# A change to a kernel

A Trainium2 kernel in raw Bass. Each change is traced through the code before it is run; then its result is given, and at the end why.

## The inputs

From the reference program:

~~~python
D_MODEL = 1024
BATCH = 1
SEQ = 1024
DEPTH = 1
DEC_BATCH = 8
DEC_SEQ = 8
PAST_LEN = 1024
PAGE_SIZE = 128
C_CONV = D_MODEL // 2
HEAD_DIM = 64
N_HEADS = D_MODEL // (2 * HEAD_DIM)
N_KV_HEADS = N_HEADS // 2
GROUP = N_HEADS // N_KV_HEADS
N_IDX_HEADS = 16
IDX_DIM = 64
TOPK_MAX = 256
Q_BLOCK = 128
CONV_WIDTH = 31
ROPE_THETA = 500000.0
ROPE_FRACTION = 4
D_MIX = C_CONV + N_HEADS * HEAD_DIM
D_FF = -(-(8 * D_MODEL) // (3 * 256)) * 256
IN_SPLIT_SIZES = (C_CONV, C_CONV, N_HEADS * HEAD_DIM, N_KV_HEADS * HEAD_DIM,
                  N_KV_HEADS * HEAD_DIM, N_IDX_HEADS * IDX_DIM, IDX_DIM)
D_IN = sum(IN_SPLIT_SIZES) + N_IDX_HEADS
kernel_name = 'hymba_conformer_dsa_decoder_step'
_drawn_inputs = setup_inputs
def setup_inputs(seed: int = 0) -> dict:
    key = jax.random.key(seed)
    ks = jax.random.split(key, 24)
    f32 = jnp.float32
    n_pages = PAST_LEN // PAGE_SIZE
    n_used = DEC_BATCH * n_pages
    n_pool = n_used + n_used // 4
    def nrm(k, shape, scale=1.0):
        return jax.random.normal(k, shape, f32) * scale
    page_table = jax.random.permutation(ks[0], n_pool)[:n_used].reshape(DEC_BATCH, n_pages).astype(jnp.int32)
    return {
        'x_prompt': nrm(ks[1], (BATCH, SEQ, D_MODEL)),
        'x_sample': nrm(ks[2], (DEC_BATCH, DEC_SEQ, D_MODEL)),
        'cache_k': nrm(ks[3], (DEPTH, n_pool, PAGE_SIZE, N_KV_HEADS, HEAD_DIM)),
        'cache_v': nrm(ks[4], (DEPTH, n_pool, PAGE_SIZE, N_KV_HEADS, HEAD_DIM)),
        'cache_idx_k': nrm(ks[5], (DEPTH, n_pool, PAGE_SIZE, IDX_DIM)),
        'state_conv': nrm(ks[6], (DEPTH, DEC_BATCH, CONV_WIDTH - 1, C_CONV), 0.5),
        'page_table': page_table,
        'attn_norm_g': 1.0 + nrm(ks[7], (DEPTH, D_MODEL), 0.1),
        'w_in': nrm(ks[8], (DEPTH, D_MODEL, D_IN), D_MODEL ** -0.5),
        'q_norm_g': 1.0 + nrm(ks[9], (DEPTH, HEAD_DIM), 0.1),
        'k_norm_g': 1.0 + nrm(ks[10], (DEPTH, HEAD_DIM), 0.1),
        'conv_dw_w': nrm(ks[11], (DEPTH, CONV_WIDTH, C_CONV), CONV_WIDTH ** -0.5),
        'conv_dw_b': nrm(ks[12], (DEPTH, C_CONV), 0.01),
        'conv_ln_g': 1.0 + nrm(ks[13], (DEPTH, C_CONV), 0.1),
        'conv_ln_b': nrm(ks[14], (DEPTH, C_CONV), 0.01),
        'w_out': nrm(ks[15], (DEPTH, D_MIX, D_MODEL), D_MIX ** -0.5),
        'ffn_norm_g': 1.0 + nrm(ks[16], (DEPTH, D_MODEL), 0.1),
        'w_gate': nrm(ks[17], (DEPTH, D_MODEL, D_FF), D_MODEL ** -0.5),
        'w_up': nrm(ks[18], (DEPTH, D_MODEL, D_FF), D_MODEL ** -0.5),
        'w_down': nrm(ks[19], (DEPTH, D_FF, D_MODEL), D_FF ** -0.5),
    }
def setup_inputs(seed=0):
    import zlib
    import numpy as np
    out = dict(_drawn_inputs(seed))
    spreads = {}
    factors = {'q_norm_g': 5.734, 'conv_dw_b': 6.399, 'conv_ln_b': 8.0}
    for name, (base, spread) in spreads.items():
        noise = np.random.default_rng([zlib.crc32(name.encode()), seed]).standard_normal(out[name].shape)
        drawn = base * np.exp(spread * noise) if base else spread * noise
        out[name] = __import__('jax').numpy.asarray(drawn.astype(out[name].dtype))
    for name, factor in factors.items():
        out[name] = (out[name] * factor).astype(out[name].dtype)
    return out
~~~

## The kernel

This version passes the check below. Parts that the changes do not touch are left out, as marked.

~~~python
from contextlib import ExitStack
import numpy as np
import concourse.bass as bass
from concourse import mybir
F32 = mybir.dt.float32
F32R = mybir.dt.float32r
BF16 = mybir.dt.bfloat16
I32 = mybir.dt.int32
ALU = mybir.AluOpType
ACT = mybir.ActivationFunctionType
AX_X = mybir.AxisListType.X
P = 128
D = 1024
S = 1024
NS, TS = 8, 8
PAST, PAGE = 1024, 128
NPG = PAST // PAGE
C = 512
NH, NKV, HD = 8, 4, 64
# ... lines 20 to 23 left out
KT = D // P
CT = C // P
SR = NS * TS
ROWS = S + SR
NT = S // P + 1
SAMPLE = NT - 1
# ... lines 30 to 32 left out
U_VAL, U_GATE, Q_AT, KV_AT = 0, C, 2 * C, 2 * C + NH * HD
# ... lines 34 to 39 left out
RMS_EPS, LN_EPS = 1e-6, 1e-5
RAW, SLOTS = 2, 6
N_KIW, N_QI, N_KV, N_Q, N_U, N_OUT, N_FFN = 0, 1, 9, 13, 17, 25, 33
FG = F // P // 2
BLOCKS = [(0, 384), (384, 768), (768, ROWS)]
ALL = [SAMPLE] + list(range(S // P))
SEL = [SAMPLE] + list(range(FIRST, S // P))
CHUNKS = [ALL, SEL, SEL, ALL, ALL, ALL, ALL]
BASE = [sum(len(c) for c in CHUNKS[:i]) for i in range(8)]
# ... lines 49 to 54 stand in the diff
def cols_of(t):
    return slice(t * P, t * P + rows_of(t))
def acc_at(t):
    return sum((j + 1) * P for j in range(FIRST, t))
def dve_parts(n):
    return max(0, n + 1 - 4 * NH)
def mask_at(t):
    return sum((j + 1) * P for j in range(t))
K_ID, K_TRI, K_COS, K_SIN = 0, P, 2 * P, 2 * P + NT * 16
# ... lines 64 to 69 left out
K_CB = K_CW + CT * W
K_LG = K_CB + CT
K_LB = K_LG + CT
K_IOTA = K_LB + CT
K_FEW = K_IOTA + 8
K_END = K_FEW + NSEL + 1
def shape_constants():
    f = np.zeros((P, K_END), np.float32)
    f[:, K_ID:K_ID + P] = np.eye(P)
    after = np.arange(P)[None, :] > np.arange(P)[:, None]
# ... lines 80 to 84 left out
    pos[:SR, SAMPLE] = PAST + np.arange(SR) % TS
# ... lines 86 to 102 left out
def decoder_program(nc, A, O):
    ctx = ExitStack()
    with ctx:
# ... lines 106 to 109 left out
        hi_t = sb("hi_t", [P, KT, ROWS], F32R)
        lo_t = sb("lo_t", [P, KT, ROWS], F32R)
# ... lines 112 to 115 left out
        kf = sb("kf", [P, K_END])
# ... lines 117 to 126 left out
        ones = sb("ones", [P, P])
# ... lines 128 to 130 left out
        lnr = sb("lnr", [P, NT])
# ... lines 132 to 189 left out
        ysq = at_w("ysq", 38912, [P, CT, 384])
        lnd = at_w("lnd", 45056, [P, 3, P])
# ... lines 192 to 196 left out
        v_new = at("v_new", 0, [TS, NS, NKV * HD])
# ... lines 198 to 210 left out
        ps = ctx.enter_context(nc.psum_tensor("ps", [P, 8, 512], F32))
# ... lines 212 to 214 left out
        consts_made = sem("consts_made")
# ... lines 216 to 273 left out
        conv_done = sem("conv_done")
        mean_mm = sem("mean_mm")
        yc_ready = sem("yc_ready")
        ysq_ready = sem("ysq_ready")
        var_mm = sem("var_mm")
        lnv_ready = sem("lnv_ready")
        lnr_ready = sem("lnr_ready")
        lnd_ready = sem("lnd_ready")
        lnb_mm = sem("lnb_mm")
        yn_ready = sem("yn_ready")
        silu_done = sem("silu_done")
        mixc_hi = sem("mixc_hi")
        mixc_lo = sem("mixc_lo")
        q_in = [sem(f"q_in{i}") for i in range(2)]
        qt_ps = sem("qt_ps")
        qt_ready = sem("qt_ready")
        qk_done = sem("qk_done")
        sm_done = sem("sm_done")
# ... lines 292 to 298 left out
        ot_ps = sem("ot_ps")
        mixa_hi = sem("mixa_hi")
        mixa_lo = sem("mixa_lo")
        sk_in = [sem(f"sk_in{i}") for i in range(2)]
        sv_in = [sem(f"sv_in{i}") for i in range(2)]
        vn_in = sem("vn_in")
# ... lines 305 to 331 left out
        ident = kf[:, K_ID:K_ID + P]
# ... lines 333 to 342 left out
        def _(sp):
# ... lines 344 to 357 left out
            def load_unit(n):
# ... lines 359 to 363 left out
                elif N_U <= n < N_OUT:
# ... lines 365 to 368 left out
            def load_x(o):
# ... lines 370 to 372 left out
                src = A["x_sample"] if t == SAMPLE else A["x_prompt"][cols_of(t), :]
                sp.dma_start(xin[0:rows_of(t), o % 3, :], src).then_inc(x_in[o % 3], 16)
# ... lines 375 to 378 left out
            sp.dma_start(kf[:, :], A["kf"]).then_inc(consts_in, 16)
# ... lines 380 to 385 left out
            sp.dma_start(O["conv_sample"][:, 0:PU - TS, :], A["state"][:, TS:PU, :]).then_inc(cst_out, 16)
# ... lines 387 to 410 left out
            for i in range(NT):
                if i >= 2:
                    sp.wait_ge(qt_ps, i - 1)
                r = rows_of(i)
# ... lines 415 to 428 left out
                    pg = sp.value_load(pages[0:1, b * NPG + j:b * NPG + j + 1], min_val=0,
                                       max_val=ck.shape[0] - 1)
                    sp.dma_start(v_b[b % 2][:, j, :],
                                 A["cache_v"][bass.ds(pg, 1)].rearrange("o s c -> s (o c)")
                                 ).then_inc(sv_in[b % 2], 16)
# ... lines 434 to 446 stand in the diff
                load_unit(25 + b)
                load_unit(26 + b)
                load_values(b)
                load_values(b + 1)
            sp.wait_ge(mixs_lo, 1)
            sp.wait_ge(mixs_hi, 1)
            sp.dma_start(x1[:, 0:SAMPLE, :], A["x_prompt"].rearrange("(t p) d -> p t d", p=P)).then_inc(x1_in, 16)
            sp.dma_start(x1[0:SR, SAMPLE, :], A["x_sample"]).then_inc(x1_in, 16)
# ... lines 455 to 467 left out
            for o in range(NT):
                t = ALL[o]
                sp.wait_ge(y_added, 1 + 2 * NT * (FG - 1) + 2 * o + 2)
                dst = O["y_sample"] if t == SAMPLE else O["y_prompt"][cols_of(t), :]
                sp.dma_start(dst, x1[0:rows_of(t), t, :]).then_inc(stores, 16)
            sp.wait_ge(stores, 16 * (6 + NT))
        @block.gpsimd
        def _(pool):
            pool.memset(half_neg[:, :], -0.5).then_inc(pool_step, 1)
            pool.memset(w_all[:, :, :], 0.0).then_inc(consts_made, 1)
            pool.memset(ones[:, :], 1.0 / C).then_inc(consts_made, 1)
# ... lines 479 to 488 left out
            def split(n):
# ... lines 490 to 495 left out
                pool.tensor_tensor(w_lo[:, n % SLOTS, 0:w], w_raw[:, n % RAW, 0:w],
                                   w_hi[:, n % SLOTS, 0:w].bitcast(F32), ALU.subtract).then_inc(split_lo, 1)
            def row_rs(q, r, width_):
                pool.wait_ge(ms_ready, q + 1)
                pool.tensor_scalar(rs[0:r, q:q + 1], ms[0:r, q:q + 1], 1.0 / width_, RMS_EPS,
                                   ALU.mult, ALU.add).then_inc(pool_step, 1)
# ... lines 502 to 504 left out
            def key_inverses():
                pool.wait_ge(head_ms, 1)
                m = SAMPLE * NKV
                pool.tensor_tensor(hk[:, 1, 0:m], hk[:, 0, 0:m], half_neg[:, 0:m], ALU.pow)
                pool.tensor_tensor(hk[0:SR, 1, m:], hk[0:SR, 0, m:], half_neg[0:SR, 0:NKV], ALU.pow).then_inc(head_rs, 1)
            def query_inverses(o):
                r = rows_of(ALL[o])
# ... lines 512 to 514 left out
            for o in range(NT):
                row_rs(o, rows_of(ALL[o]), D)
# ... lines 517 to 527 left out
            for k in range(len(BLOCKS)):
                pool.wait_ge(lnv_ready, k + 1)
                pool.tensor_tensor(lnr[:, 3 * k:3 * k + 3], lnr[:, 3 * k:3 * k + 3], half_neg[:, 0:3],
                                   ALU.pow).then_inc(lnr_ready, 1)
            pool.wait_ge(mixc_lo, len(BLOCKS))
# ... lines 533 to 535 left out
            for o in range(NT):
                row_rs(NT + o, rows_of(ALL[o]), D)
            for j in range(6):
                split(N_FFN + j)
            with pool.Fori(0, FG - 1) as g:
                for j in range(6):
# ... lines 542 to 546 left out
                    elif j == 4:
# ... lines 548 to 553 left out
                    pool.tensor_tensor(w_lo[:, slot, :], w_raw[:, raw, :], w_hi[:, slot, :].bitcast(F32),
                                       ALU.subtract).then_inc(split_lo, 1)
        @block.tensor
        def _(pe):
# ... lines 558 to 618 left out
            pe.transpose(ps[0:NI, 5, SR:2 * SR], wi_tok[0:SR, SAMPLE, :], ident[0:SR, 0:SR]).then_inc(kit_ps, 1)
            pe.wait_ge(kit_ready, 6)
            pe.matmul(ps[:, 5, 0:SR], kf[0:NI, K_E:K_E + P], wts[:, :], start=True, stop=True).then_inc(wx_done, 1)
# ... lines 622 to 660 left out
            for b in range(NS):
# ... lines 662 to 665 left out
                for j, (a, z) in enumerate(KB):
# ... lines 667 to 677 left out
            for t in range(S // P):
                for p in range(2):
                    pe.transpose(ps[:, 2 * p + t // 4, (t % 4) * P:(t % 4 + 1) * P],
                                 k_tok[:, t, p * P:(p + 1) * P], ident)
            for p in range(2):
                mm = pe.transpose(ps[:, 4, p * SR:(p + 1) * SR], k_tok[0:SR, SAMPLE, p * P:(p + 1) * P],
                                  ident[0:SR, 0:SR])
            mm.then_inc(kt_ps, 1)
            pe.wait_ge(kt_ready, 3)
            for ct in range(CT):
                for g in range(2):
                    n = N_U + 2 * ct + g
                    pe.wait_ge(split_lo, n + 1)
                    for j, (a, z) in enumerate(BLOCKS):
# ... lines 692 to 696 left out
                        for k in range(KT):
                            w = unit(n, k, P)
                            mm = three(ps[:, s % 8, 0:z - a], *w, hi_t[:, k, a:z], lo_t[:, k, a:z],
# ... lines 700 to 704 left out
            for ct in range(CT):
                pe.transpose(ps[0:PU, 0, ct * P:(ct + 1) * P], u_last[:, ct, 0:PU], ident)
                mm = pe.transpose(ps[0:SR, 1, ct * P:(ct + 1) * P], u_last[:, ct, PU:], ident)
            mm.then_inc(ut_ps, 1)
            pe.wait_ge(cst_ready, 2)
            NA = NH * (S // P)
            def query_transposes(i):
                pe.wait_ge(q_in[i % 2], 16 * (i // 2 + 1))
                if i > 1:
                    pe.wait_ge(mixa_hi, i - 1)
                    pe.wait_ge(mixa_lo, i - 1)
                r = rows_of(i)
                for j in range(4):
                    mm = pe.transpose(ps[:, 7, j * P:j * P + r], q_ld[0:r, i % 2, j * P:(j + 1) * P], ident[0:r, 0:r])
# ... lines 719 to 722 left out
            def scores(n):
                i, h = divmod(n, NH)
                if h == 0:
                    pe.wait_ge(qt_ready, i + 1)
                if n >= 2:
                    pe.wait_ge(sm_done, n - 1)
                kh, pair, j = head(h)
                half = slice(kh * HD, (kh + 1) * HD)
# ... lines 731 to 736 left out
            def turn(n):
# ... lines 738 to 743 left out
                for s in range(i + 1):
                    mm = pe.transpose(ps[:, 4 + s // 4, (s % 4) * P:(s % 4 + 1) * P],
                                      sm[:, n % 4, s * P:(s + 1) * P], ident)
# ... lines 747 to 752 left out
                if h == 0 and i > 0:
                    pe.wait_ge(o_ready, i)
                for s in range(i + 1):
                    mm = pe.matmul(ps[:, 6, h * HD:(h + 1) * HD], pt[:, n % 2, s * P:(s + 1) * P],
                                   v_tok[:, s, (h // 2) * HD:(h // 2 + 1) * HD], start=(s == 0), stop=(s == i))
                mm.then_inc(pv_done, 1)
# ... lines 759 to 767 stand in the diff
                    scores(n)
                if n >= 2 and n - 2 < NA:
                    turn(n - 2)
                if n >= 3:
                    values(n - 3)
                if n % NH == 5 and n < NA:
# ... lines 774 to 805 stand in the diff
                    pe.wait_ge(sk_in[par], 16 * NPG * (pr + 1))
                    pe.wait_ge(ktn_ready, b + 1)
                    if par == 0:
                        pe.wait_ge(qblk_ready, 1)
                        if pr > 0:
                            pe.wait_ge(sexp_done, pr)
                    rows = slice(par * SR, (par + 1) * SR)
                    for j, (a, z) in enumerate(KB):
# ... lines 814 to 819 left out
            def turn_outputs(pr):
# ... lines 821 to 823 left out
                for p in range(2):
                    mm = pe.transpose(ps[:, 7, p * P:(p + 1) * P], o_s[:, p * P:(p + 1) * P], ident)
                mm.then_inc(sot_ps, 1)
            sample_scores(0)
            for pr in range(NS // 2):
# ... lines 829 to 831 left out
                for s in range(NPG + 1):
                    w = P if s < NPG else TS
                    mm = pe.transpose(ps[0:w, 3 + s // 4, (s % 4) * P:(s % 4 + 1) * P],
                                      p_s[:, s * P:s * P + w], ident)
# ... lines 836 to 839 left out
                pe.wait_ge(vn_in, 16)
                for par in range(2):
                    b = 2 * pr + par
                    pe.wait_ge(sv_in[par], 16 * NPG * (pr + 1))
                    rows = slice(par * SR, (par + 1) * SR)
                    for s in range(NPG + 1):
                        k = P if s < NPG else TS
                        v = v_b[par][:, s, :] if s < NPG else v_new[:, b, :]
# ... lines 848 to 858 left out
            for o in range(NT):
                transpose_rows(NT + o, xn1[0:rows_of(ALL[o]), o % 2, :], rows_of(ALL[o]))
# ... lines 861 to 863 left out
            with pe.Fori(0, FG) as g:
                for c in range(2):
                    for gu in range(2):
                        n = N_FFN + 2 * c + gu
                        pe.wait_ge(split_lo, g * 6 + (n + 1))
                        for j, (a, z) in enumerate(BLOCKS):
                            done = 3 * c + j
                            pe.wait_ge(f_ready if gu else silu_f, g * 6 + (1 + max(0, done - 2)))
                            for k in range(KT):
                                w = unit(n, k, P)
                                mm = three(ps[:, 3 * gu + j, 0:z - a], *w, hi_t[:, k, a:z], lo_t[:, k, a:z],
# ... lines 875 to 879 left out
                for o in range(NT):
                    t = ALL[o]
                    r = rows_of(t)
# ... lines 883 to 892 left out
        def _(act):
            steps = [0]
            def link(ins):
                steps[0] += 1
                ins.then_inc(act_step, 1)
                act.wait_ge(act_step, steps[0])
            def square_rows(q, src, junk, r):
                if q > 0:
                    act.wait_ge(ms_ready, q)
                act.activation(junk[0:r, :], src, ACT.Square, accum_out=ms[0:r, q:q + 1]).then_inc(ms_ready, 1)
            def take_hi(q):
                t = ALL[q % NT]
                r = rows_of(t)
# ... lines 906 to 924 left out
            act.dma_start(O["ki_prompt"].rearrange("(t p) d -> p t d", p=P), kiw[:, 0:SAMPLE, 0:ID]).then_inc(stores, 16)
            act.dma_start(O["ki_sample"], kiw[0:SR, SAMPLE, 0:ID]).then_inc(stores, 16)
            for c in (1, 2):
                for o, t in enumerate(CHUNKS[c]):
                    r = rows_of(t)
                    act.wait_ge(proj_done, BASE[c] + o + 1)
                    act.activation(qi_tok[0:r, t - FIRST, (c - 1) * 512:c * 512],
                                   ps[0:r, 4 if t == SAMPLE else t, :], ACT.Copy).then_inc(proj_evac, 1)
            act.wait_ge(kit_ps, 1)
            for b in range(2):
                for half in range(2):
                    act.activation(ki_t[half * ID:(half + 1) * ID, b * 512:(b + 1) * 512], ps[0:ID, 6 + b, :],
                                   ACT.Copy).then_inc(kit_ready, 1)
            act.activation(kin_t[:, :], ps[0:ID, 5, 0:SR], ACT.Copy).then_inc(kit_ready, 1)
            act.activation(wts[:, :], ps[0:NI, 5, SR:2 * SR], ACT.Copy).then_inc(kit_ready, 1)
# ... lines 940 to 964 left out
            for b in range(NS):
                if b >= 2:
                    act.wait_ge(sidx_mm, b - 1)
                act.activation(kis_t[b % 2][:, PAST:SKEYS], kin_t[:, b * TS:(b + 1) * TS], ACT.Copy).then_inc(kin_done, 1)
# ... lines 969 to 972 left out
            def take_keys_values(o):
                t = CHUNKS[3][o]
                r = rows_of(t)
                src = ps[0:r, 4 if t == SAMPLE else t, :]
                act.wait_ge(proj_done, BASE[3] + o + 1)
                act.activation(v_tok[0:r, t, :], src[:, 256:512], ACT.Copy)
                act.activation(k_tok[0:r, t, :], src[:, 0:256], ACT.Copy).then_inc(proj_evac, 1)
            act.wait_ge(masks_ready, 1)
            for i in range(HALVINGS):
                act.wait_ge(sel_mid, i + 1)
                for k in COUNT_ACT:
                    work, place, r = select_tile(k)
                    act.activation(place, work, ACT.Sign, bias=s_mid[0:r, k:k + 1], scale=-1.0,
# ... lines 986 to 994 left out
            act.activation(hsq_k[:, 0:SAMPLE, :], k_tok[:, 0:SAMPLE, :], ACT.Square)
            act.activation(hsq_k[0:SR, SAMPLE, :], k_tok[0:SR, SAMPLE, :], ACT.Square).then_inc(head_sq, 1)
            for o in range(NT + 1):
                if o < NT:
                    t = ALL[o]
                    r = rows_of(t)
                    src = ps[0:r, 4 if t == SAMPLE else t, :]
# ... lines 1002 to 1005 left out
                    for a in range(2):
                        ins = act.activation(
                            qs[:, a * 256:(a + 1) * 256].rearrange("p (r k d) -> p k r d", r=2, k=2),
                            src[:, a * 256:(a + 1) * 256].rearrange("p (k r d) -> p k r d", k=2, r=2), ACT.Copy)
# ... lines 1010 to 1012 left out
                    act.activation(hsq[0:r, :], qs, ACT.Square).then_inc(proj_evac, 1)
                if o > 0:
                    r = rows_of(ALL[o - 1])
                    act.wait_ge(q_ready, o)
                    act.dma_start(q_scr[ALL[o - 1], 0:r, :], qst[0:r, (o - 1) % 3, :]).then_inc(q_out[(o - 1) % 3], 16)
                if o == 1:
                    act.wait_ge(k_ready, 1)
                    act.dma_start(O["k_prompt"].rearrange("(t p) d -> p t d", p=P), k_tok[:, 0:SAMPLE, :]).then_inc(stores, 16)
                    act.dma_start(O["k_sample"], k_tok[0:SR, SAMPLE, :]).then_inc(stores, 16)
                    act.dma_start(O["v_prompt"].rearrange("(t p) d -> p t d", p=P), v_tok[:, 0:SAMPLE, :]).then_inc(stores, 16)
                    act.dma_start(O["v_sample"].rearrange("b t c -> (b t) c"), v_tok[0:SR, SAMPLE, :]).then_inc(stores, 16)
# ... lines 1024 to 1026 left out
            for p in range(2):
                act.activation(k_t[:, p, 0:S], wide(2 * p, S), ACT.Copy).then_inc(kt_ready, 1)
            act.activation(k_t[:, :, S:ROWS], ps[:, 4, 0:2 * SR].rearrange("p (a c) -> p a c", a=2), ACT.Copy
                           ).then_inc(kt_ready, 1)
            act.wait_ge(stores, 16 * 6)
            for ct in range(CT):
                for j, (a, z) in enumerate(BLOCKS):
# ... lines 1034 to 1040 left out
            act.activation(cst[0:PU, 0, :], ps[0:PU, 0, :], ACT.Copy).then_inc(cst_ready, 1)
            act.activation(cst[:, 1, :], ps[0:SR, 1, :], ACT.Copy).then_inc(cst_ready, 1)
            act.wait_ge(cst_ready, 2)
            act.dma_start(O["conv_prompt"], cst[0:PU, 0, :]).then_inc(cst_out, 16)
            act.dma_start(O["conv_sample"][:, PU - TS:PU, :], cst[:, 1, :]).then_inc(cst_out, 16)
            NA = NH * (S // P)
            def take_queries(i):
                act.wait_ge(qt_ps, i + 1)
                r = rows_of(i)
                act.activation(q_t[:, i % 2, :, 0:r], ps[:, 7, :].rearrange("p (j c) -> p j c", j=4)[:, :, 0:r],
                               ACT.Copy).then_inc(qt_ready, 1)
            def exps(n):
# ... lines 1053 to 1055 left out
                act.activation(sm[:, n % 4, 0:keys], sm[:, n % 4, 0:keys], ACT.Exp, bias=stat[:, 0, n % 16:n % 16 + 1],
                               scale=HD ** -0.5, accum_out=stat[:, 1, n % 16:n % 16 + 1]).then_inc(exp_done, 1)
            def take_weights(n):
                keys = (n // NH + 1) * P
                act.wait_ge(pt_ps, n + 1)
                if n >= 2:
                    act.wait_ge(pv_done, n - 1)
                act.activation(pt[:, n % 2, 0:min(keys, 512)], ps[:, 4, 0:min(keys, 512)], ACT.Copy
                               ).then_inc(pt_act, 1)
            def take_outputs(i):
# ... lines 1066 to 1071 stand in the diff
                    if n % NH == 0 and n >= 2 * NH:
                        act.wait_ge(o_ready, n // NH - 1)
                    exps(n)
                if n >= 2 and n - 2 < NA:
# ... lines 1076 to 1094 stand in the diff
                               ).then_inc(sot_ready, 1)
            for pr in range(NS // 2):
                for par in range(2):
                    b = 2 * pr + par
                    if b == 0:
                        act.wait_ge(mixc_lo, len(BLOCKS))
                        act.wait_ge(mixa_lo, S // P)
# ... lines 1102 to 1104 left out
                    act.activation(kt_b[par][:, :, PAST:SKEYS], k_t[:, :, S + b * TS:S + (b + 1) * TS], ACT.Copy
# ... lines 1106 to 1110 left out
                act.activation(p_s[:, :], wide(0, SKEYS), ACT.Exp, bias=stat[:, 0, 0:1], scale=HD ** -0.5,
# ... lines 1112 to 1115 left out
                act.activation(pt_s[:, 0:NPG, :], wide(3, NPG * P).rearrange("p (s c) -> p s c", s=NPG), ACT.Copy
                               ).then_inc(spt_ready, 1)
                act.activation(pt_s[0:TS, NPG, :], ps[0:TS, 5, 0:P], ACT.Copy).then_inc(spt_ready, 1)
# ... lines 1119 to 1122 left out
            act.activation(hi_t[:, CT:KT, cols_of(SAMPLE)], mix_s[:, :, :], ACT.Copy).then_inc(mixs_hi, 1)
            for o in range(NT + 1):
                if o < NT:
                    t = ALL[o]
                    act.wait_ge(x1_ready, NT + o + 1)
                    square_rows(NT + o, x1[0:rows_of(t), t, :], sq1, rows_of(t))
# ... lines 1129 to 1132 left out
            with act.Fori(0, FG) as g:
                for m in range(7):
                    if m < 6:
                        a, z = BLOCKS[m % 3]
                        act.wait_ge(gate_mm, g * 6 + (m + 1))
                        act.wait_ge(f_ready, g * 6 + (1 + max(0, m - 1)))
                        act.activation(sg[:, m % 2, 0:z - a], ps[:, m % 3, 0:z - a], ACT.Silu).then_inc(silu_f, 1)
                    if m > 0:
                        c, j = divmod(m - 1, 3)
                        a, z = BLOCKS[j]
# ... lines 1143 to 1145 left out
                        act.activation(f_hi[:, c, a:z], ff[:, (m - 1) % 2, 0:z - a], ACT.Copy).then_inc(f_hi_ready, 1)
        @block.vector
        def _(dve):
            steps = [0]
            def link(ins):
                steps[0] += 1
                ins.then_inc(dve_step, 1)
                dve.wait_ge(dve_step, steps[0])
# ... lines 1154 to 1159 left out
            def take_lo(q):
                t = ALL[q % NT]
                r = rows_of(t)
                dve.wait_ge(hi_ready, q + 1)
                for half in range(2):
                    b = 2 * (q % NT % 4) + half
                    ks = slice(4 * half, 4 * half + 4)
                    ins = dve.tensor_tensor(lo_t[:, ks, cols_of(t)],
                                            ps[:, b, :].rearrange("p (k c) -> p k c", k=4)[:, :, 0:r],
                                            hi_t[:, ks, cols_of(t)].bitcast(F32), ALU.subtract)
                ins.then_inc(lo_ready, 1)
            def rope(x, cos, sin, t1, t2):
# ... lines 1172 to 1174 left out
                return dve.tensor_tensor(x[:, :, 0:16], t1, t2, ALU.add)
            def rope_tile(x, t, heads):
                r = rows_of(t)
                cos = kf[0:r, K_COS + 16 * t:K_COS + 16 * t + 16].unsqueeze(1).broadcast_to([r, heads, 16])
                sin = kf[0:r, K_SIN + 16 * t:K_SIN + 16 * t + 16].unsqueeze(1).broadcast_to([r, heads, 16])
                t1, t2 = (rt[0:r, i, 0:heads * 16].rearrange("p (h d) -> p h d", h=heads) for i in range(2))
                return rope(x, cos, sin, t1, t2)
            dve.memset(lnr[:, :], 1.0)
            link(dve.memset(rt[:, :, :], 0.0))
            dve.wait_ge(g_in, 16)
            for o in range(NT + 1):
                if o < NT:
                    r = rows_of(ALL[o])
# ... lines 1188 to 1192 left out
            for t0, t1, r in ((0, SAMPLE, P), (SAMPLE, NT, SR)):
                cos = kf[0:r, K_COS + 16 * t0:K_COS + 16 * t1].rearrange("p (t d) -> p t d", d=16)
                sin = kf[0:r, K_SIN + 16 * t0:K_SIN + 16 * t1].rearrange("p (t d) -> p t d", d=16)
# ... lines 1196 to 1208 left out
            dve.wait_ge(consts_made, 1)
# ... lines 1210 to 1213 left out
            for i in range(NSEL):
                t = FIRST + i
                a0, keys = acc_at(t), (t + 1) * P
                for h in range(NI):
# ... lines 1218 to 1220 left out
                    if h == 0:
                        dve.tensor_scalar(acc[:, a0:a0 + t * P], rl[:, n % 2, 0:t * P], w, None, ALU.mult)
                        dve.scalar_tensor_tensor(acc[:, a0 + t * P:a0 + keys], rl[:, n % 2, t * P:keys], w,
                                                 kf[:, K_TRI:K_TRI + P], ALU.mult, ALU.add).then_inc(acc_done, 1)
                    else:
                        dve.wait_ge(acc_done, n)
                        dve.scalar_tensor_tensor(acc[:, a0:a0 + keys], rl[:, n % 2, 0:keys], w, acc[:, a0:a0 + keys],
                                                 ALU.mult, ALU.add).then_inc(acc_done, 1)
# ... lines 1229 to 1247 left out
            dve.tensor_tensor(s_mid[:, :], s_lo[:, :], s_w[:, 0, :], ALU.add).then_inc(sel_mid, 1)
            dve.wait_ge(sel_mid, 1)
            for i in range(HALVINGS):
# ... lines 1251 to 1260 left out
                if i < HALVINGS - 1:
                    link(dve.tensor_tensor(s_lo[:, :], s_lo[:, :], s_add[:, :], ALU.add))
                    dve.tensor_tensor(s_mid[:, :], s_lo[:, :], s_w[:, i + 1, :], ALU.add).then_inc(sel_mid, 1)
# ... lines 1264 to 1311 left out
            for o in range(NT):
# ... lines 1313 to 1317 left out
                dve.tensor_scalar(hs[0:r, o % 2, :], hs[0:r, o % 2, :], 1.0 / HD, RMS_EPS,
                                  ALU.mult, ALU.add).then_inc(head_ms, 1)
# ... lines 1320 to 1372 left out
            def conv_taps(first, last):
                for q in range(first, last):
# ... lines 1375 to 1377 left out
                    w = kf[:, K_CW + q:K_CW + q + 1]
# ... lines 1379 to 1381 left out
                    if j == 0:
                        bias = kf[:, K_CB + ct:K_CB + ct + 1]
                        dve.tensor_scalar(yp, up, w, bias, ALU.mult, ALU.add)
                        link(dve.tensor_scalar(ys, un, w, bias, ALU.mult, ALU.add))
                    elif j < W - 1:
                        dve.scalar_tensor_tensor(yp, up, w, yp, ALU.mult, ALU.add)
                        link(dve.scalar_tensor_tensor(ys, un, w, ys, ALU.mult, ALU.add))
                    else:
                        dve.scalar_tensor_tensor(yp, up, w, yp, ALU.mult, ALU.add).then_inc(conv_done, 1)
                        dve.scalar_tensor_tensor(ys, un, w, ys, ALU.mult, ALU.add).then_inc(conv_done, 1)
# ... lines 1392 to 1396 left out
            for ct in range(CT):
                new = u[:, ct, PU + S:].rearrange("p (b w) -> p b w", b=NS)[:, :, PU:]
                for j, (a, z) in enumerate(BLOCKS):
# ... lines 1400 to 1416 left out
            NA = NH * (S // P)
            def mask_scores(n):
# ... lines 1419 to 1425 left out
                dve.tensor_tensor_reduce(sm[:, n % 4, 0:keys], wide(2 * (n % 2), keys),
                                         mneg[:, mask_at(i):mask_at(i) + keys], 1.0, -3.0e38, ALU.add, ALU.max,
                                         mx[:, n % 2:n % 2 + 1]).then_inc(sm_done, 1)
                dve.wait_ge(sm_done, n + 1)
# ... lines 1430 to 1445 left out
                    dve.wait_ge(ot_ps, i)
                dve.tensor_tensor(o_tok[:, :].rearrange("p (h d) -> p h d", d=HD),
                                  ps[:, 6, :].rearrange("p (h d) -> p h d", d=HD),
                                  rinv[:, :].unsqueeze(2).broadcast_to([P, NH, HD]), ALU.mult).then_inc(o_ready, 1)
            def lows(i):
# ... lines 1451 to 1458 stand in the diff
                if n >= 2 and n - 2 < NA:
                    take_weights(n - 2)
                if n < NA:
                    until = TAPS_BESIDE_U * (CT - 1) + -(-(CT * W - TAPS_BESIDE_U * (CT - 1)) * sum(weight[:n + 1])
                                                         // sum(weight))
                    conv_taps(taken, until)
                    taken = until
                if n % NH == 2 and n > NH:
# ... lines 1467 to 1499 stand in the diff
                kh, pair, j = (h // 2) % 2, h // 4, (h // 4) * 2 + h % 2
                half = slice(kh * HD, (kh + 1) * HD)
                ins = dve.tensor_copy(q_blk[half, :, pair, h * TS:(h + 1) * TS],
                                      q_t[half, 0, j, 0:SR].rearrange("p (b t) -> p b t", b=NS))
            ins.then_inc(qblk_ready, 1)
# ... lines 1505 to 1522 left out
            dve.tensor_tensor(lo_t[:, CT:KT, cols_of(SAMPLE)], mix_s[:, :, :],
                              hi_t[:, CT:KT, cols_of(SAMPLE)].bitcast(F32), ALU.subtract).then_inc(mixs_lo, 1)
            dve.wait_ge(x1_in, 32)
            for n in range(2 * NT):
                t, c = ALL[n % NT], n // NT
                r = rows_of(t)
                dve.wait_ge(proj_done, BASE[5] + n + 1)
                xs = x1[0:r, t, c * 512:(c + 1) * 512]
                dve.tensor_tensor(xs, xs, ps[0:r, 4 if t == SAMPLE else t, :], ALU.add).then_inc(x1_ready, 1)
            dve.wait_ge(g_in, 32)
            for o in range(NT + 1):
                if o < NT:
                    t = ALL[o]
                    r = rows_of(t)
# ... lines 1537 to 1541 left out
            with dve.Fori(0, FG) as g:
                for m in range(7):
                    if m < 6:
                        a, z = BLOCKS[m % 3]
# ... lines 1546 to 1552 left out
                    if m > 0:
                        c, j = divmod(m - 1, 3)
                        a, z = BLOCKS[j]
                        dve.wait_ge(f_hi_ready, g * 6 + m)
                        dve.tensor_tensor(f_lo[:, c, a:z], ff[:, (m - 1) % 2, 0:z - a], f_hi[:, c, a:z].bitcast(F32),
                                          ALU.subtract).then_inc(f_lo_ready, 1)
                dve.wait_ge(y_added, g * (2 * NT) + 1)
                for o in range(NT):
                    t = ALL[o]
                    r = rows_of(t)
                    for nh in range(2):
                        dve.wait_ge(down_mm, g * (2 * NT) + (2 * o + nh + 2))
                        xs = x1[0:r, t, nh * 512:(nh + 1) * 512]
                        dve.tensor_tensor(xs, xs, ps[0:r, 6 + nh, :], ALU.add).then_inc(y_added, 1)
_OUTS = [
    ("y_prompt", (S, D), (1, S, D)), ("y_sample", (SR, D), (NS, TS, D)),
    ("k_prompt", (S, NKV * HD), (1, 1, S, NKV, HD)), ("v_prompt", (S, NKV * HD), (1, 1, S, NKV, HD)),
    ("ki_prompt", (S, ID), (1, 1, S, ID)), ("conv_prompt", (W - 1, C), (1, 1, W - 1, C)),
    ("k_sample", (SR, NKV * HD), (1, NS, TS, NKV, HD)), ("v_sample", (NS, TS, NKV * HD), (1, NS, TS, NKV, HD)),
    ("ki_sample", (SR, ID), (1, NS, TS, ID)), ("conv_sample", (NS, W - 1, C), (1, NS, W - 1, C)),
]
def kernel(**inputs):
# ... lines 1575 to 1580 left out
    def spread(row, at, kf):
        kf[:, at:at + row.size] = row.reshape(1, -1)
# ... lines 1583 to 1587 left out
    f[:, K_CB:K_LG] = by_channel(a["conv_dw_b"][0])
    f[:, K_LG:K_LB] = by_channel(a["conv_ln_g"][0])
    f[:, K_LB:K_IOTA] = by_channel(a["conv_ln_b"][0])
# ... lines 1591 to 1605 left out
    O = {k: nc.dram_tensor(f"out_{k}", s, F32, kind="ExternalOutput").ap() for k, s, _ in _OUTS}
# ... lines 1607 to 1609 left out
~~~

## The check

Each version is built for the chip and then run in the instruction-level simulator with its race detector on. The run must end, and the outputs must be finite and agree with the reference within bounds. A version can fail by a data race, a semaphore race, a deadlock, NaN or inf, wrong values, a read of memory that it has not written, or a refusal by the build. The simulator fills memory that was never written with NaN and refuses most reads of bytes that still belong to an earlier tile.

## Change 1, to the kernel above

~~~diff
--- before.py
+++ after.py
@@ -49,6 +49,8 @@
 COUNT_ACT = (2, 4, NSEL)
 COUNT_DVE = tuple(k for k in range(NSEL + 1) if k not in COUNT_ACT)
 HALVINGS = 11
+CONV_TILES = 6
+LN_AT = (48, 49, 50, 55, 56, 57, 58, 63, 64)
 TAPS_BESIDE_U = 14
 def rows_of(t):
     return SR if t == SAMPLE else P
@@ -434,13 +436,13 @@
             sp.wait_ge(conv_done, 2 * CT)
             load_keys(0)
             load_values(0)
-            sp.wait_ge(mixa_lo, S // P)
-            sp.wait_ge(mixa_hi, S // P)
-            sp.dma_start(v_new[:, :, :], O["v_sample"].rearrange("b t c -> t b c")).then_inc(vn_in, 16)
             sp.wait_ge(mixc_lo, len(BLOCKS))
             sp.wait_ge(cst_out, 16 * 3)
             load_keys(1)
             load_values(1)
+            sp.wait_ge(mixa_lo, S // P)
+            sp.wait_ge(mixa_hi, S // P)
+            sp.dma_start(v_new[:, :, :], O["v_sample"].rearrange("b t c -> t b c")).then_inc(vn_in, 16)
             for b in range(2, NS, 2):
                 load_keys(b)
                 load_keys(b + 1)
@@ -759,9 +761,41 @@
             def output_transposes(i):
                 pe.wait_ge(o_ready, i + 1)
                 pe.wait_ge(qt_ready, min(i + 2, S // P + 1))
+                if sum(v < NH * (i + 1) + 3 for v in LN_AT) // 3 > 0:
+                    pe.wait_ge(yn_ready, sum(v < NH * (i + 1) + 3 for v in LN_AT) // 3)
                 for j in range(4):
                     mm = pe.transpose(ps[:, 7, j * P:(j + 1) * P], o_tok[:, j * P:(j + 1) * P], ident)
                 mm.then_inc(ot_ps, 1)
+            def layer_norm_sum(v):
+                k = v // 3
+                a, z = BLOCKS[k]
+                if v == 0:
+                    pe.wait_ge(conv_done, 2 * CT)
+                    pe.wait_ge(consts_made, 2)
+                if v % 3 == 0:
+                    pe.wait_ge(qt_ready, min(S // P + 1, (LN_AT[v] - 5) // NH + 2))
+                    pe.wait_ge(mixa_hi, (LN_AT[v] - 3) // NH)
+                    pe.wait_ge(mixa_lo, (LN_AT[v] - 3) // NH)
+                    if k > 0:
+                        pe.wait_ge(yn_ready, k)
+                    for ct in range(CT):
+                        mm = pe.matmul(ps[:, 7, 0:z - a], ones[:, :], y[:, ct, a:z], start=(ct == 0), stop=(ct == CT - 1))
+                    mm.then_inc(mean_mm, 1)
+                elif v % 3 == 1:
+                    pe.wait_ge(ysq_ready, k + 1)
+                    for t in range(3 * k, 3 * k + 3):
+                        r = rows_of(t)
+                        for ct in range(CT):
+                            mm = pe.matmul(ps[0:r, 7, t:t + 1], ysq[:, ct, t * P - a:t * P - a + r], ones[:, 0:1],
+                                           start=(ct == 0), stop=(ct == CT - 1))
+                    mm.then_inc(var_mm, 1)
+                else:
+                    pe.wait_ge(lnd_ready, k + 1)
+                    for t in range(3 * k, 3 * k + 3):
+                        r = rows_of(t)
+                        mm = pe.matmul(ps[:, 7, t * P - a:t * P - a + r], ones[0:r, :], lnd[0:r, t % 3, 0:r],
+                                       start=True, stop=True)
+                    mm.then_inc(lnb_mm, 1)
             query_transposes(0)
             for n in range(NA + 3):
                 if n < NA:
@@ -774,32 +808,11 @@
                     query_transposes(n // NH + 1)
                 if n % NH == 3 and n > NH:
                     output_transposes(n // NH - 1)
+                if n in LN_AT:
+                    layer_norm_sum(LN_AT.index(n))
             output_transposes(S // P - 1)
-            pe.wait_ge(conv_done, 2 * CT)
-            pe.wait_ge(consts_made, 2)
-            pe.wait_ge(sm_done, NA)
-            for k, (a, z) in enumerate(BLOCKS):
-                if k > 0:
-                    pe.wait_ge(yc_ready, k)
-                for ct in range(CT):
-                    mm = pe.matmul(ps[:, 2, 0:z - a], ones[:, :], y[:, ct, a:z], start=(ct == 0), stop=(ct == CT - 1))
-                mm.then_inc(mean_mm, 1)
-                pe.wait_ge(ysq_ready, k + 1)
-                for t in range(3 * k, 3 * k + 3):
-                    r = rows_of(t)
-                    for ct in range(CT):
-                        mm = pe.matmul(ps[0:r, 3, t:t + 1], ysq[:, ct, t * P - a:t * P - a + r], ones[:, 0:1],
-                                       start=(ct == 0), stop=(ct == CT - 1))
-                mm.then_inc(var_mm, 1)
-                pe.wait_ge(lnd_ready, k + 1)
-                for t in range(3 * k, 3 * k + 3):
-                    r = rows_of(t)
-                    mm = pe.matmul(ps[:, 4, t * P - a:t * P - a + r], ones[0:r, :], lnd[0:r, t % 3, 0:r],
-                                   start=True, stop=True)
-                mm.then_inc(lnb_mm, 1)
             pe.wait_ge(mixa_hi, S // P)
             pe.wait_ge(mixa_lo, S // P)
-            pe.wait_ge(yn_ready, len(BLOCKS))
             def sample_scores(pr):
                 for par in range(2):
                     b = 2 * pr + par
@@ -1066,6 +1079,21 @@
                 act.wait_ge(ot_ps, i + 1)
                 act.activation(hi_t[:, CT:KT, cols_of(i)], ps[:, 7, :].rearrange("p (j c) -> p j c", j=4), ACT.Copy
                                ).then_inc(mixa_hi, 1)
+            def layer_norm_step(v):
+                k = v // 3
+                a, z = BLOCKS[k]
+                if v % 3 == 0:
+                    act.wait_ge(yc_ready, k + 1)
+                    if k > 0:
+                        act.wait_ge(var_mm, k)
+                    act.activation(ysq[:, :, 0:z - a], y[:, :, a:z], ACT.Square).then_inc(ysq_ready, 1)
+                elif v % 3 == 2:
+                    act.wait_ge(yn_ready, k + 1)
+                    for ct in range(CT):
+                        ins = act.activation(y[:, ct, a:z], y[:, ct, a:z], ACT.Silu,
+                                             bias=kf[:, K_LB + ct:K_LB + ct + 1], scale=kf[:, K_LG + ct:K_LG + ct + 1])
+                    link(ins)
+                    act.activation(hi_t[:, 0:CT, a:z], y[:, :, a:z], ACT.Copy).then_inc(mixc_hi, 1)
             take_queries(0)
             for n in range(NA + 3):
                 if n < NA:
@@ -1076,19 +1104,11 @@
                     take_weights(n - 2)
                 if n % NH == 6 and n < NA:
                     take_queries(n // NH + 1)
-                if n % NH == 4 and n > NH or n == NA + 2:
-                    take_outputs(n // NH - 1 if n < NA else S // P - 1)
-            for k, (a, z) in enumerate(BLOCKS):
-                act.wait_ge(yc_ready, k + 1)
-                if k > 0:
-                    act.wait_ge(var_mm, k)
-                act.activation(ysq[:, :, 0:z - a], y[:, :, a:z], ACT.Square).then_inc(ysq_ready, 1)
-                act.wait_ge(yn_ready, k + 1)
-                for ct in range(CT):
-                    ins = act.activation(y[:, ct, a:z], y[:, ct, a:z], ACT.Silu, bias=kf[:, K_LB + ct:K_LB + ct + 1],
-                                         scale=kf[:, K_LG + ct:K_LG + ct + 1])
-                link(ins)
-                act.activation(hi_t[:, 0:CT, a:z], y[:, :, a:z], ACT.Copy).then_inc(mixc_hi, 1)
+                if n % NH == 4 and n > NH:
+                    take_outputs(n // NH - 1)
+                if n - 1 in LN_AT:
+                    layer_norm_step(LN_AT.index(n - 1))
+            take_outputs(S // P - 1)
             def take_sample_outputs(pr):
                 act.wait_ge(sot_ps, pr + 1)
                 act.activation(o_st[:, :, pr, :], ps[:, 7, 0:2 * P].rearrange("p (a c) -> p a c", a=2), ACT.Copy
@@ -1451,8 +1471,40 @@
                 dve.wait_ge(mixa_hi, i + 1)
                 dve.tensor_tensor(lo_t[:, CT:KT, cols_of(i)], ps[:, 7, :].rearrange("p (j c) -> p j c", j=4),
                                   hi_t[:, CT:KT, cols_of(i)].bitcast(F32), ALU.subtract).then_inc(mixa_lo, 1)
+            def layer_norm_step(v):
+                k = v // 3
+                a, z = BLOCKS[k]
+                if v % 3 == 0:
+                    dve.wait_ge(mean_mm, k + 1)
+                    for ct in range(CT):
+                        ins = dve.tensor_tensor(y[:, ct, a:z], y[:, ct, a:z], ps[:, 7, 0:z - a], ALU.subtract)
+                    ins.then_inc(yc_ready, 1)
+                elif v % 3 == 1:
+                    dve.wait_ge(var_mm, k + 1)
+                    if k == len(BLOCKS) - 1:
+                        dve.tensor_scalar(lnr[0:SR, SAMPLE:NT], ps[0:SR, 7, SAMPLE:NT], LN_EPS, None, ALU.add)
+                    full = slice(3 * k, min(3 * k + 3, SAMPLE))
+                    dve.tensor_scalar(lnr[:, full], ps[:, 7, full], LN_EPS, None, ALU.add).then_inc(lnv_ready, 1)
+                    dve.wait_ge(lnr_ready, k + 1)
+                    if k > 0:
+                        dve.wait_ge(lnb_mm, k)
+                    for t in range(3 * k, 3 * k + 3):
+                        r = rows_of(t)
+                        ins = dve.tensor_scalar(lnd[0:r, t % 3, 0:r], ident[0:r, 0:r], lnr[0:r, t:t + 1], float(C),
+                                                ALU.mult, ALU.mult)
+                    ins.then_inc(lnd_ready, 1)
+                else:
+                    dve.wait_ge(lnb_mm, k + 1)
+                    for ct in range(CT):
+                        ins = dve.tensor_tensor(y[:, ct, a:z], y[:, ct, a:z], ps[:, 7, 0:z - a], ALU.mult)
+                    ins.then_inc(yn_ready, 1)
+            def conv_lows(k):
+                a, z = BLOCKS[k]
+                dve.wait_ge(mixc_hi, k + 1)
+                dve.tensor_tensor(lo_t[:, 0:CT, a:z], y[:, :, a:z], hi_t[:, 0:CT, a:z].bitcast(F32), ALU.subtract
+                                  ).then_inc(mixc_lo, 1)
             taken = TAPS_BESIDE_U * (CT - 1)
-            weight = [n // NH + 1 for n in range(NA)]
+            weight = [n // NH + 1 if n < NH * CONV_TILES else 0 for n in range(NA)]
             for n in range(NA + 3):
                 if n < NA:
                     mask_scores(n)
@@ -1467,33 +1519,12 @@
                     outputs(n // NH - 1)
                 if n % NH == 4 and n > NH:
                     lows(n // NH - 1)
+                if n - 1 in LN_AT:
+                    layer_norm_step(LN_AT.index(n - 1))
+                if n - 2 in LN_AT[2::3]:
+                    conv_lows(LN_AT.index(n - 2) // 3)
+            conv_lows(len(BLOCKS) - 1)
             lows(S // P - 1)
-            dve.wait_ge(conv_done, 2 * CT)
-            for k, (a, z) in enumerate(BLOCKS):
-                dve.wait_ge(mean_mm, k + 1)
-                for ct in range(CT):
-                    ins = dve.tensor_tensor(y[:, ct, a:z], y[:, ct, a:z], ps[:, 2, 0:z - a], ALU.subtract)
-                ins.then_inc(yc_ready, 1)
-                dve.wait_ge(var_mm, k + 1)
-                if k == 2:
-                    dve.tensor_scalar(lnr[0:SR, SAMPLE:NT], ps[0:SR, 3, SAMPLE:NT], LN_EPS, None, ALU.add)
-                full = slice(3 * k, min(3 * k + 3, SAMPLE))
-                dve.tensor_scalar(lnr[:, full], ps[:, 3, full], LN_EPS, None, ALU.add).then_inc(lnv_ready, 1)
-                dve.wait_ge(lnr_ready, k + 1)
-                if k > 0:
-                    dve.wait_ge(lnb_mm, k)
-                for t in range(3 * k, 3 * k + 3):
-                    r = rows_of(t)
-                    ins = dve.tensor_scalar(lnd[0:r, t % 3, 0:r], ident[0:r, 0:r], lnr[0:r, t:t + 1], float(C),
-                                            ALU.mult, ALU.mult)
-                ins.then_inc(lnd_ready, 1)
-                dve.wait_ge(lnb_mm, k + 1)
-                for ct in range(CT):
-                    ins = dve.tensor_tensor(y[:, ct, a:z], y[:, ct, a:z], ps[:, 4, 0:z - a], ALU.mult)
-                ins.then_inc(yn_ready, 1)
-                dve.wait_ge(mixc_hi, k + 1)
-                dve.tensor_tensor(lo_t[:, 0:CT, a:z], y[:, :, a:z], hi_t[:, 0:CT, a:z].bitcast(F32), ALU.subtract
-                                  ).then_inc(mixc_lo, 1)
             link(dve.memset(q_blk[:, :, :, :], 0.0))
             dve.wait_ge(qt_ready, S // P + 1)
             for h in range(NH):
~~~

### Trace

**Step 1. Hunks in order.**
- Constants: adds `CONV_TILES = 6` and `LN_AT = (48, 49, 50, 55, 56, 57, 58, 63, 64)`.
- Sync queue: `load_keys(1)` and `load_values(1)` move ahead of the `mixa_lo`/`mixa_hi` waits and the `v_new` load.
- TensorE: `output_transposes` gains a `yn_ready` wait. `layer_norm_sum(v)` puts the mean, variance and broadcast sums in PSUM bank 7 (formerly banks 2, 3, 4) inside the attention loop. The tail block goes, with its `sm_done` and final `yn_ready` waits.
- ScalarE: `layer_norm_step` runs at `n - 1 in LN_AT`; `take_outputs(7)` moves after the loop.
- VectorE: `layer_norm_step` at `n - 1 in LN_AT`, `conv_lows` at `n - 2 in LN_AT[2::3]`, plus one `conv_lows(len(BLOCKS) - 1)` after the loop. `weight` is zero from n = 48.

**Step 2. Convolution finished before the first sum?**
`weight` covers n < 48, so at n = 47 the sum ratio is 1 and `until` reaches CT*W. PE at n = 48 waits `conv_done` 2*CT = 8. From n = 48 on, `conv_taps(taken, until)` is an empty range. `consts_made` 2 covers `ones`. This place is ordered.

**Step 3. Who writes bank 7, in TensorE order.**
With NH = 8, NA = 64 and n running 0 to 66: n=45 query_transposes(6); 48, 49, 50 LN v=0,1,2 (block 0); 51 output_transposes(5); 53 query_transposes(7); 55, 56, 57 v=3,4,5 (block 1); 58 v=6 (block 2 mean); 59 output_transposes(6); 61 query_transposes(8); 63 v=7; 64 v=8; after the loop output_transposes(7). Blocks 0 and 1 lie whole between other users. Block 2 is interleaved with two of them.

**Step 4. Block 0 by hand.**
v=0 at n=48 waits `qt_ready` min(9, 43//8+2) = 7, given by ScalarE take_queries(6) at n=46, and `mixa_hi`/`mixa_lo` 45//8 = 5, lows(4) at n=44. So bank 7 is free. VectorE subtracts the mean at n=49 and raises `yc_ready` 1; ScalarE squares, `ysq_ready` 1; PE v=1 waits it, so the variance write follows the mean read. v=2 waits `lnd_ready` 1, which follows the variance read. Then output_transposes(5) counts v < 51: 3//3 = 1, and waits `yn_ready` 1, the last read of the broadcast. No cycle appears: each wait names an event of the same or an earlier iteration that does not need the waiter. Block 0 holds.

**Step 5. Block 1.**
v=3 at n=55 waits `qt_ready` 50//8+2 = 8 (ScalarE n=54), `mixa` 52//8 = 6 (lows(5) at n=52) and `yn_ready` 1. v=4 and v=5 chain as before. v=6 at n=58 waits `yn_ready` 2, from VectorE at n=58. That step stands after whatever outputs(6) needs, values(55), which PE issues earlier at n=58. Ordered, and live.

**Step 6. Can output_transposes(6) overwrite the block 2 mean before it is read?**
v=6 writes `ps[:, 7, 0:320]` at n=58. VectorE reads it at n=59: `dve.tensor_tensor(y[:, ct, a:z], y[:, ct, a:z], ps[:, 7, 0:z - a], ALU.subtract)`, then `yc_ready` 3. PE at n=59 runs output_transposes(6), writing all 512 columns of bank 7. Its waits are `o_ready` 7, `qt_ready` min(8, 9) = 8, and `yn_ready` sum(v < 59)//3 = 7//3 = 2.
- `o_ready` 7 comes from `outputs(n // NH - 1)` at VectorE n=58, before the read at n=59.
- `qt_ready` 8 came from ScalarE at n=54.
- `yn_ready` 2 belongs to block 1.
None follows the read.

Could the earlier PE work at n=59 imply it? scores(59) waits `sm_done` 58. The turn and values lines are partly left out, but VectorE takes the weights of 57 before its layer-norm step at n=59, and those come from turn(57), which precedes the transposes. The events after the subtract are `yc_ready` 3 and its consequences, or mask_scores(60), which needs a later scores(60). No printed wait of PE before the transposes names any of them. The read and the overwrite are therefore unordered: a data race in bank 7. The Trainium skill's PSUM page adds that two engines on one bank and quadrant at once are a collision, with no arbitration.

**Step 7. Is v=7 at n=63 safe against query_transposes(8)?**
query_transposes(8) at n=61 waits mixa 7, after lows(6) at VectorE n=60, so it does not itself hit the mean. ScalarE copies it out in take_queries(8) at n=62, columns 0:64 of each j, raising `qt_ready` 9. v=7 at n=63 writes `ps[0:r, 7, t:t + 1]` for t = 6, 7, 8, inside columns 0:64, and waits only `ysq_ready` 3, raised by ScalarE at n=59 or 60-side work before take_queries(8). The `qt_ready` wait sits only under `v % 3 == 0`. values(60) depends on ScalarE's weights copy at n=62, which stands before take_queries(8) in that iteration. No printed wait orders the pair; a second race.

**Step 8. Correction to step 7.**
ScalarE's v=6 step is at exactly n=59, since 59 - 1 = 58. The conclusion is unchanged.

**Step 9. Is `conv_lows(2)` issued once?**
LN_AT[2::3] = (50, 57, 64); n - 2 = 64 at n = 66, which range(67) includes. So conv_lows(2) runs inside the loop and again after it. `mixc_lo` reaches 3 after the first and 4 after the second. The sync queue's `sp.wait_ge(mixc_lo, len(BLOCKS))` passes at 3 while the repeat still reads `y` and writes `lo_t`. Whether `load_keys(1)` overlies `y` depends on left-out layout lines. The values written are the same, so this alone does not change numbers.

**Step 10. Remaining places.**
output_transposes(7) waits `yn_ready` 9//3 = 3, from VectorE n=65: live. The `v_new` load still precedes PE's `vn_in` wait, and nothing it waits on needs it. Moving `load_keys(1)` ahead of mixa touches buffers whose placement is left out. The removed `sm_done` NA wait guarded banks 2 to 4, no longer used by the sums. Operand kinds are those of the old block.

**Step 11. Weighing.**
No deadlock was found, and operands stay legal. The first fault met is step 6: output_transposes(6) against the mean subtraction, unordered on every schedule. Step 7 is a second of the same kind, step 9 a lesser possible one. Wrong values could result, but a detector of unordered accesses should report the bank 7 pair first. The forecast is a data race.

Verdict before the run: it fails with a data race (chance of passing: 4 in 100).

### Result

The version failed with a data race.

~~~text
PsumBankConflict: PSUM bank conflict (core 0): DVE READ(ps) and the earlier PE WRITE(ps) both use PSUM bank 7, partitions 0-31, and nothing orders them: the earlier instruction is PE instruction #2603 and engine DVE is only synchronized with PE instructions through #2591.
Prior Instruction I-6582 :  PE Matmult out=[dt.float32@ps_set+3968:[[4096, 128], [1, 128]]] in=[dt.float32@kf_set:[[1023, 128], [1, 128]], dt.float32@o_tok_83_set+384:[[512, 128], [1, 128]]] start_tensor_calc=True stop_tensor_calc=True is_transpose=True tile_size=(128, 128) tile_position=(0, 0)  update:S[ot_ps]++1
Current Instruction I-11278 : DVE TensorTensor wait:S[mean_mm]>=3 out=[dt.float32@y_75_set+768:[[4352, 128], [1, 320]]] in=[dt.float32@y_75_set+768:[[4352, 128], [1, 320]], dt.float32@ps_set+3584:[[4096, 128], [1, 320]]] op=AluOpType.subtract 
~~~

## Trying a fix

Step 6 found this: the `mean_mm>=3` subtract at DVE reads columns 3584 on, bank 7; PE instruction #2603, updating `ot_ps`, writes there, unordered past #2591. Block 2's `LN_AT` entries must follow `query_transposes(8)`; moving them also cures steps 7 and 9, which added waits would not.

~~~diff
--- before.py
+++ after.py
@@ -51,5 +51,5 @@
 HALVINGS = 11
 CONV_TILES = 6
-LN_AT = (48, 49, 50, 55, 56, 57, 58, 63, 64)
+LN_AT = (48, 49, 50, 55, 56, 57, 63, 64, 65)
 TAPS_BESIDE_U = 14
 def rows_of(t):
~~~

At n=63 the mean sum waits `qt_ready` 9 and `mixa` 7, so both interleaved users have left bank 7; `output_transposes(7)` then waits `yn_ready` 3. ScalarE and VectorE take the last step at n=66, inside the loop, and `conv_lows(2)` runs only after it. No cyclic wait appears. The remaining risk lies in left-out layout lines under the moved loads and `ysq`, which the first message may have hidden. Chance of passing: 90 in 100.

The patched version passed the check.

The run confirms that the new `LN_AT` passes; the patched version was not run on a chip. It cures the fault. "which added waits would not" holds only for the repeated call of step 9 itself, not for the order of its accesses: waits for `yc_ready` 3 and `qt_ready` 9 could order the pairs of steps 6 and 7, so "must follow" is too strong for those two. Instruction #2603 shares the bank but writes its columns 384 to 511, beyond the 320 that the subtract reads; the three earlier transposes of the same call cover those 320. The patch moves the third mean sum from n=58 to n=63, still inside the attention loop. The forecast's risk under `ysq` and the moved loads guessed at left-out lines.

## Why change 1 failed

A PSUM read must be ordered before another engine's next write to the same bank and 32-partition quadrant. The `yn_ready` guard floors to whole blocks, 7//3 = 2, so a third block whose mean alone is in the bank adds no wait. Before the change the sums used banks 2, 3 and 4 after all of the prompt's attention transposes, so nothing else wrote between their steps. A chip can lose the mean before it is used.

The trace in hindsight. Step 6 decided it. Its list of the events after the subtract leaves out `conv_lows(1)`, which VectorE also runs at n=59 and which raises `mixc_lo` to 2; no printed TensorE wait names `mixc_lo`, so the finding stands. Step 10 overstates that the removed wait "guarded banks 2 to 4": `sm_done` counts reads of the score banks, which cover 2 and 3; bank 4 holds the weight transposes, whose copy raises `pt_act`. This does not affect the forecast.

Step 7's second race was not run to; it stands as likely, since parts of the turn and values code are left out. The patched version lacks it, because v=6 waits `qt_ready` 9. Step 9's double `conv_lows(2)` is real in the failing version: 64 + 2 = 66 lies inside the loop. The patched version lacks it too, since 65 + 2 = 67 lies outside. Whether its read of `y` raced with `load_keys(1)` rested on left-out layout lines.

To carry over. When a several-step chain through one PSUM bank is scheduled by a table inside a loop with other users of that bank, list every user in issue order and check that any user falling between a chain's write and its read on another engine is made to wait for that read; a guard that floors to whole blocks, like `// 3` here, misses a block already begun.
